# A change to a kernel

A Trainium2 kernel in Tile for eight cores. Each change is traced through the code before it is run; then its result is given, and at the end why.

## The reference

~~~python
import jax, jax.numpy as jnp
from jax import lax
import numpy as np
D_MODEL = 1024
BATCH = 1
SEQ = 1024
DEPTH = 1
HEAD_DIM = 64
FOX_HEADS = 8
DIL_GROUPS = ((128, 1), (512, 4), (2048, 16))
DIL_HEADS_PER_GROUP = 4
DIL_HEADS = DIL_HEADS_PER_GROUP * len(DIL_GROUPS)
D_FF = 4 * D_MODEL
ROPE_THETA = 500000.0
ROPE_DIM = HEAD_DIM // 4
Q_BLOCK = 128
EPS = 1e-6
NEG_INF = -1e30
FOX_W = FOX_HEADS * HEAD_DIM
DIL_W = DIL_HEADS * HEAD_DIM
DIL_OUT_W = DIL_HEADS_PER_GROUP * HEAD_DIM
IN_SPLIT_SIZES = (FOX_W, FOX_W, FOX_W, FOX_HEADS, DIL_W, DIL_W, DIL_W, D_MODEL, D_MODEL)
D_IN = sum(IN_SPLIT_SIZES)
kernel_name = 'hybrid_fox_dilated_gated_block'
def _rms_norm(x, g):
    xf = x.astype(jnp.float32)
    y = xf * lax.rsqrt(jnp.mean(xf * xf, axis=-1, keepdims=True) + EPS)
    return (y * g.astype(jnp.float32)).astype(x.dtype)
def _partial_rope(x, positions):
    half = ROPE_DIM // 2
    inv_freq = jnp.power(jnp.float32(ROPE_THETA), -jnp.arange(half, dtype=jnp.float32) * 2.0 / ROPE_DIM)
    ang = positions.astype(jnp.float32)[:, None] * inv_freq[None, :]
    cos = jnp.cos(ang)[None, :, None, :]
    sin = jnp.sin(ang)[None, :, None, :]
    xf = x.astype(jnp.float32)
    x1 = xf[..., :half]
    x2 = xf[..., half:ROPE_DIM]
    out = jnp.concatenate([x1 * cos - x2 * sin, x2 * cos + x1 * sin, xf[..., ROPE_DIM:]], axis=-1)
    return out.astype(x.dtype)
def _fox_attention(q, k, v, log_f):
    B, S, H, D = q.shape
    nb = S // Q_BLOCK
    scale = D ** -0.5
    F = jnp.cumsum(log_f, axis=1)
    F_k = jnp.transpose(F, (0, 2, 1))[:, :, None, :]
    k_pos = jnp.arange(S)
    q_blocks = jnp.swapaxes(q.reshape(B, nb, Q_BLOCK, H, D), 0, 1)
    F_blocks = jnp.swapaxes(F.reshape(B, nb, Q_BLOCK, H), 0, 1)
    def one_block(args):
        q_blk, F_blk, i = args
        s = jnp.einsum('bqhd,bkhd->bhqk', q_blk, k, preferred_element_type=jnp.float32) * scale
        s = s + jnp.transpose(F_blk, (0, 2, 1))[..., None] - F_k
        q_pos = i * Q_BLOCK + jnp.arange(Q_BLOCK)
        mask = k_pos[None, :] <= q_pos[:, None]
        s = jnp.where(mask[None, None], s, NEG_INF)
        p = jax.nn.softmax(s, axis=-1)
        return jnp.einsum('bhqk,bkhd->bqhd', p.astype(v.dtype), v)
    out = lax.map(one_block, (q_blocks, F_blocks, jnp.arange(nb)))
    return jnp.swapaxes(out, 0, 1).reshape(B, S, H, D)
def _dilated_group(q, k, v, window, dilation):
    B, S, H, D = q.shape
    L = S // dilation
    W = window // dilation
    blk = W
    Lp = -(-L // blk) * blk
    nb = Lp // blk
    N = B * dilation
    scale = D ** -0.5
    def to_sub(t):
        t = jnp.transpose(t.reshape(B, L, dilation, H, D), (0, 2, 1, 3, 4)).reshape(N, L, H, D)
        t = jnp.pad(t, ((0, 0), (0, Lp - L), (0, 0), (0, 0)))
        return t.reshape(N, nb, blk, H, D)
    def with_prev(t):
        prev = jnp.pad(t[:, :-1], ((0, 0), (1, 0), (0, 0), (0, 0), (0, 0)))
        return jnp.concatenate([prev, t], axis=2)
    qs = to_sub(q)
    k2 = with_prev(to_sub(k))
    v2 = with_prev(to_sub(v))
    s = jnp.einsum('nbqhd,nbkhd->nbhqk', qs, k2, preferred_element_type=jnp.float32) * scale
    a = jnp.arange(blk)
    kk = jnp.arange(2 * blk)
    bidx = jnp.arange(nb)
    diff = blk + a[:, None] - kk[None, :]
    key_idx = bidx[:, None] * blk - blk + kk[None, :]
    mask = ((diff >= 0) & (diff <= W))[None, :, :] & (key_idx >= 0)[:, None, :]
    s = jnp.where(mask[None, :, None], s, NEG_INF)
    m = jnp.max(s, axis=-1, keepdims=True)
    p = jnp.exp(s - m)
    denom = jnp.sum(p, axis=-1, keepdims=True)
    lse = (m + jnp.log(denom))[..., 0]
    out = jnp.einsum('nbhqk,nbkhd->nbqhd', (p / denom).astype(v.dtype), v2)
    out = out.reshape(N, Lp, H, D)[:, :L]
    out = jnp.transpose(out.reshape(B, dilation, L, H, D), (0, 2, 1, 3, 4)).reshape(B, S, H, D)
    lse = jnp.transpose(lse, (0, 1, 3, 2)).reshape(N, Lp, H)[:, :L]
    lse = jnp.transpose(lse.reshape(B, dilation, L, H), (0, 2, 1, 3)).reshape(B, S, H)
    return out, lse
def _dilated_mixture(q, k, v):
    outs, lses = [], []
    for g, (window, dilation) in enumerate(DIL_GROUPS):
        sl = slice(g * DIL_HEADS_PER_GROUP, (g + 1) * DIL_HEADS_PER_GROUP)
        o, lse = _dilated_group(q[:, :, sl], k[:, :, sl], v[:, :, sl], window, dilation)
        outs.append(o)
        lses.append(lse)
    outs = jnp.stack(outs, axis=0)
    alpha = jax.nn.softmax(jnp.stack(lses, axis=0), axis=0)
    return jnp.sum(alpha[..., None].astype(outs.dtype) * outs, axis=0)
def setup_float32(seed: int = 0) -> dict:
    key = jax.random.key(0)
    ks = jax.random.split(key, 12)
    f32 = jnp.float32
    def nrm(k, shape, fan_in):
        return jax.random.normal(k, shape, f32) * (fan_in ** -0.5)
    return {
        'x': jax.random.normal(ks[0], (BATCH, SEQ, D_MODEL), f32),
        'norm_attn_g': 1.0 + 0.02 * jax.random.normal(ks[1], (DEPTH, D_MODEL), f32),
        'w_in': nrm(ks[2], (DEPTH, D_MODEL, D_IN), D_MODEL),
        'b_forget': 2.0 + 0.5 * jax.random.normal(ks[3], (DEPTH, FOX_HEADS), f32),
        'w_branch_a': nrm(ks[4], (DEPTH, FOX_W, D_MODEL), FOX_W),
        'w_branch_b': nrm(ks[5], (DEPTH, DIL_OUT_W, D_MODEL), DIL_OUT_W),
        'w_out': nrm(ks[6], (DEPTH, D_MODEL, D_MODEL), D_MODEL),
        'norm_mlp_g': 1.0 + 0.02 * jax.random.normal(ks[7], (DEPTH, D_MODEL), f32),
        'w_up': nrm(ks[8], (DEPTH, D_MODEL, D_FF), D_MODEL),
        'w_down': nrm(ks[9], (DEPTH, D_FF, D_MODEL), D_FF),
        'norm_final_g': 1.0 + 0.02 * jax.random.normal(ks[10], (D_MODEL,), f32),
    }
def reference_float32(x, norm_attn_g, w_in, b_forget, w_branch_a, w_branch_b, w_out,
              norm_mlp_g, w_up, w_down, norm_final_g):
    B, S, _ = x.shape
    positions = jnp.arange(S)
    split_points = [int(v) for v in np.cumsum(IN_SPLIT_SIZES)[:-1]]
    for l in range(DEPTH):
        h = _rms_norm(x, norm_attn_g[l])
        proj = h @ w_in[l]
        qa, ka, va, fa, qb, kb, vb, ga, gb = jnp.split(proj, split_points, axis=-1)
        log_f = jax.nn.log_sigmoid(fa.astype(jnp.float32) + b_forget[l].astype(jnp.float32))
        oa = _fox_attention(qa.reshape(B, S, FOX_HEADS, HEAD_DIM),
                            ka.reshape(B, S, FOX_HEADS, HEAD_DIM),
                            va.reshape(B, S, FOX_HEADS, HEAD_DIM), log_f)
        qb = _partial_rope(qb.reshape(B, S, DIL_HEADS, HEAD_DIM), positions)
        kb = _partial_rope(kb.reshape(B, S, DIL_HEADS, HEAD_DIM), positions)
        ob = _dilated_mixture(qb, kb, vb.reshape(B, S, DIL_HEADS, HEAD_DIM))
        ya = oa.reshape(B, S, FOX_W) @ w_branch_a[l]
        yb = ob.reshape(B, S, DIL_OUT_W) @ w_branch_b[l]
        mixed = jax.nn.sigmoid(ga) * ya + jax.nn.sigmoid(gb) * yb
        x = x + mixed @ w_out[l]
        h = _rms_norm(x, norm_mlp_g[l])
        x = x + jnp.square(jax.nn.relu(h @ w_up[l])) @ w_down[l]
    return _rms_norm(x, norm_final_g)
_drawn_inputs = setup_float32
def setup_float32(seed=0):
    import zlib
    import numpy as np
    out = dict(_drawn_inputs(seed))
    spreads = {}
    factors = {'norm_attn_g': 6.822, 'norm_mlp_g': 8.932, 'norm_final_g': 8.483}
    for name, (base, spread) in spreads.items():
        noise = np.random.default_rng([zlib.crc32(name.encode()), seed]).standard_normal(out[name].shape)
        drawn = base * np.exp(spread * noise) if base else spread * noise
        out[name] = __import__('jax').numpy.asarray(drawn.astype(out[name].dtype))
    for name, factor in factors.items():
        out[name] = (out[name] * factor).astype(out[name].dtype)
    return out
def setup_inputs():
    return {k: jnp.asarray(v).astype(jnp.bfloat16) for k, v in setup_float32(0).items()}
def reference(**inputs):
    out = reference_float32(**{k: v.astype(jnp.float32) for k, v in inputs.items()})
    return jax.tree.map(lambda v: v.astype(jnp.bfloat16), out)
~~~

## The kernel

This version passes the check below.

~~~python
import numpy as np
import concourse.bass as bass
from concourse import mybir
F32 = mybir.dt.float32
BF16 = mybir.dt.bfloat16
F16 = mybir.dt.float16
ACT = mybir.ActivationFunctionType
ALU = mybir.AluOpType
AX = mybir.AxisListType
NEG = -1.0e30
EPS = 1e-6
NW = 15
GROUPS = [list(range(8))]
def input_shard_spec():
    return {"x": (None, ("core_a", "core_b", "hbm"), None)}
def _np_bf16():
    import ml_dtypes
    return ml_dtypes.bfloat16
def _tables():
    i = np.arange(128)
    tau = np.where(i < 64, 2 * i, 2 * (i - 64) + 1)
    m = np.arange(128)
    out = {}
    out["ident"] = np.eye(128)
    out["perm"] = np.eye(128)[:, tau]
    ok = tau[None, :] <= tau[:, None]
    out["fS"] = np.where(ok, 0, NEG)
    d = m[:, None] - m[None, :]
    g2 = [np.where((d % 8 == 0) & (d + 128 * j >= 0), 0, NEG) for j in (3, 2, 1, 0)]
    g1 = [np.where((d % 2 == 0) & (d + 128 * j >= 0) & (d + 128 * j <= 256), 0, NEG) for j in (0, 1, 2)]
    MS, MT = [], []
    for p in range(2):
        g0 = {}
        for e in (-1, 0, 1):
            diff = (2 * m + p)[:, None] - (128 * e + tau)[None, :]
            g0[e] = np.where((diff >= 0) & (diff <= 128), 0, NEG)
        blocks = g2 + [g0[0], g0[1], g1[0], g1[1], g0[-1], g1[2]]
        MS.append(np.concatenate(blocks, 1))
        MT.append(np.concatenate([b.T for b in blocks], 1))
    out["MS"] = np.stack(MS)
    out["MT"] = np.stack(MT)
    inv = np.power(np.float32(500000.0), -np.arange(8, dtype=np.float32) * 2.0 / 16)
    def cs(t):
        a = (t.astype(np.float32)[..., None] * inv).astype(np.float32)
        c, s_ = np.cos(a), np.sin(a)
        return np.concatenate([c, c, s_, s_], -1).astype(np.float32)
    ropeA = cs(128 * np.arange(8)[None, :] + tau[:, None]).reshape(128, 256)
    ropeB = np.stack([cs(2 * (128 * np.arange(4)[None, :] + m[:, None]) + p).reshape(128, 128) for p in range(2)])
    tri = (tau[:, None] <= tau[None, :]).astype(np.float32)
    return out, np.concatenate([tri, np.ones((128, 128), np.float32), ropeA], 1), ropeB
def kernel(tc, ins, outs):
    nc = tc.nc
    x = ins["x"]
    w_in = ins["w_in"][0].rearrange("(k p) c -> p k c", p=128)
    wa_d = ins["w_branch_a"][0].rearrange("(k p) c -> p k c", p=128)
    wb_d = ins["w_branch_b"][0].rearrange("(k p) c -> p k c", p=128)
    wo_d = ins["w_out"][0].rearrange("(k p) c -> p k c", p=128)
    wu_d = ins["w_up"][0].rearrange("(k p) c -> p k c", p=128)
    wd_d = ins["w_down"][0].rearrange("(k p) c -> p k c", p=128)
    out = outs[0]
    bf = _np_bf16()
    tabs, tri_np, ropeB_np = _tables()
    inl = {k: nc.inline_tensor(np.ascontiguousarray(v.astype(bf)), name="tb_" + k) for k, v in tabs.items()}
    inl_tri = nc.inline_tensor(np.ascontiguousarray(tri_np.astype(np.float32)), name="tb_tri")
    inl_rb = nc.inline_tensor(np.ascontiguousarray(ropeB_np), name="tb_ropeb")
    from contextlib import ExitStack
    st = ExitStack()
    with st:
        cst = st.enter_context(tc.sbuf_pool(name="cst", bufs=1))
        wk = st.enter_context(tc.sbuf_pool(name="wk", bufs=1))
        w8 = st.enter_context(tc.sbuf_pool(name="w8", bufs=NW))
        ps = st.enter_context(tc.psum_pool(name="ps", bufs=2))
        BUFS = {"s": 3, "t": 2, "v": 1, "m": 1, "g": 1}
        def P(tag, name, shape=(128, 512), dt=F32):
            return ps.tile(list(shape), dt, name=name, tag=tag, bufs=BUFS[tag])
        def slot(name, shape, dt=BF16):
            return w8.tile(list(shape), dt, name=name, tag="w")
        ld = nc.sync.dma_start
        st.enter_context(tc.manual_schedule())
        chain = []
        def after(ins, name):
            tc.add_manual_dep(ins.ins, name, mybir.DependencyInfo(mybir.DependencyClass.Sync, mybir.DependencyReason.DATA),
                              reason="pace")
        def bulk(out_, in_, gate=None, depth=5, p0=0, p1=4):
            n = max(1, out_.shape[1] // 4)
            for h in range(p0, min(p1, out_.shape[1] // n)):
                d = ld(out=out_[:, h * n:(h + 1) * n, :], in_=in_[:, h * n:(h + 1) * n, :])
                if len(chain) >= depth:
                    after(d, chain[-depth].ins.name)
                if gate is not None:
                    after(d, gate.ins.name)
                chain.append(d)
        nc.scalar.preload_act_table_set("natural_log_exp_and_others")
        wz = wk.tile([128, 512], BF16, name="wz", tag="rc", bufs=2)
        nc.vector.memset(wz[:], 0.0)
        def warm(n):
            for i in range(n):
                pz = P("t", "pz")
                nc.tensor.matmul(pz[:], wz[:, 0:128], wz[:], start=True, stop=True)
        warm(9)
        xo = cst.tile([128, 1024], BF16, name="xo")
        ld(out=xo[:], in_=x[0])
        perm = cst.tile([128, 128], BF16, name="perm")
        nc.scalar.dma_start(out=perm[:], in_=inl["perm"][:, :])
        ident = cst.tile([128, 128], BF16, name="ident")
        ld(out=ident[:], in_=inl["ident"][:, :])
        g1v = cst.tile([128, 8], BF16, name="g1v")
        nc.gpsimd.dma_start(out=g1v[:], in_=ins["norm_attn_g"][0].rearrange("(k p) -> p k", p=128))
        pid = nc.sync.partition_id()
        par = pid % 2
        hj = pid // 2
        f64 = pid * 64
        j64 = hj * 64
        QB, KB, VB = 1544, 2312, 3080
        GA = 3848
        WA = slot("WA", [128, 8, 336])
        WB = slot("WB", [128, 8, 448])
        def lw(t, c, off, n=64):
            ld(out=t[:, :, c:c + n], in_=w_in[:, :, bass.ds(off, n)], allow_slow_non_contiguous=True)
        lw(WA, 0, j64 + VB)
        lw(WA, 64, f64 + 1024)
        lw(WA, 128, j64 + KB)
        lw(WA, 192, pid + 1536, 1)
        bfor = cst.tile([128, 1], BF16, name="bfor")
        ld(out=bfor[:], in_=ins["b_forget"][0:1, bass.ds(pid, 1)].to_broadcast([128, 1]))
        hTa = slot("hTa", [128, 4096], F16)
        hTb = slot("hTb", [128, 4096], F16)
        hown = slot("hown", [128, 8, 512], F16)
        HC = [t[:, i * 2048:(i + 1) * 2048].rearrange("p (r f) -> p r f", r=8) for t in (hTa, hTb) for i in range(2)]
        def hk(k, r0, r1):
            return HC[k // 2][:, r0:r1, (k % 2) * 128:(k % 2 + 1) * 128]
        idh = cst.tile([128, 128], F16, name="idh")
        nhalf = cst.tile([128, 1], F32, name="nhalf")
        epsv = cst.tile([128, 1], F32, name="epsv")
        nc.vector.memset(nhalf[:], -0.5)
        nc.vector.memset(epsv[:], EPS)
        QK = cst.tile([128, 5632], F16, name="QK")
        qf, kf, k0 = QK[:, 0:1024], QK[:, 1024:2048], QK[:, 2048:3072]
        k1, k2 = QK[:, 3072:3584], QK[:, 3584:4096]
        qD = QK[:, 4096:5632].rearrange("p (g c) -> p g c", g=3)
        aA = cst.tile([128, 8, 216], F16, name="aA")
        aB = cst.tile([128, 4, 450], F16, name="aB")
        F4 = cst.tile([128, 8, 4], F16, name="F4")
        xrA = wk.tile([128, 8, 65], F32, name="xrA", tag="junk", bufs=2)
        xrB = wk.tile([128, 4, 5, 16], F32, name="xrB")
        zf = wk.tile([128, 8], F32, name="zf")
        one8 = wk.tile([128, 8], F32, name="one8")
        G = nc.gpsimd
        def memsets():
            G.memset(aA[:].rearrange("p r (a c) -> p r a c", a=3)[:, :, 0:2, 64:65], 1.0)
            G.memset(aB[:, :, 384:385], 1.0)
            G.memset(aB[:, :, 449:450], 1.0)
            G.memset(F4[:, :, 0:1], 64.0)
            G.memset(one8[:], 1.0)
        wd = []
        def load_wd(i, gate=None):
            n_, c = i // 4, i % 4
            t = slot("wd%d" % i, [128, 8, 512])
            bulk(t[:], wd_d[:, c * 8:(c + 1) * 8, n_ * 512:(n_ + 1) * 512], gate)
            wd.append(t)
        sq = wk.tile([128, 2], F32, name="sq")
        rs1 = wk.tile([128, 1], F32, name="rs1")
        junk = wk.tile([128, 1024], BF16, name="junk", tag="junk", bufs=2)
        jk0 = wk.tile([128, 1024], BF16, name="jk0", tag="junk", bufs=2)
        nc.scalar.activation(junk[:, 0:512], xo[:, 0:512], ACT.Square, accum_out=sq[:, 0:1])
        nc.vector.tensor_tensor_reduce(jk0[:, 0:512], xo[:, 512:1024], xo[:, 512:1024], 1.0, 0.0, ALU.mult, ALU.add, accum_out=sq[:, 1:2])
        nc.vector.tensor_scalar(sq[:, 1:2], sq[:, 1:2], 1.0 / 1024, EPS, ALU.mult, ALU.add)
        nc.scalar.activation(rs1[:], sq[:, 0:1], ACT.Ln, bias=sq[:, 1:2], scale=1.0 / 1024)
        nc.scalar.activation(rs1[:], rs1[:], ACT.Exp, scale=-0.5)
        g1f = cst.tile([128, 8], F32, name="g1f")
        nc.vector.tensor_copy(g1f[:], g1v[:])
        dg = wk.tile([128, 128], F16, name="dg")
        nc.vector.tensor_scalar(dg[:], perm[:], rs1[:], None, ALU.mult)
        hs_ = wk.tile([128, 8, 128], F16, name="hsend", tag="xt", bufs=3)
        px = [P("s", "px", (128, 4, 128)) for _ in range(2)]
        for k in (0, 1, 4, 5, 2, 3, 6, 7):
            nc.tensor.matmul(px[k // 4][:, k % 4, :], xo[:, k * 128:(k + 1) * 128], dg[:], start=True, stop=True)
        warm(14)
        for c in (0, 1):
            sent = nc.vector.tensor_tensor(hs_[:, 2 * c:2 * c + 2, :], px[0][:, 2 * c:2 * c + 2, :],
                                    g1f[:, 2 * c:2 * c + 2].unsqueeze(2).to_broadcast([128, 2, 128]), ALU.mult)
        for k in range(4, 8):
            nc.scalar.activation(hs_[:, k, :], px[1][:, k % 4, :], ACT.Copy, scale=g1f[:, k:k + 1])
        nc.vector.tensor_copy(idh[:], ident[:])
        nc.vector.memset(QK[64:128, :], 0.0)
        nc.vector.memset(QK[64:68, 0:1024], 64.0)
        nc.vector.memset(QK[64:65, 0:1024], 0.0)
        nc.vector.memset(QK[64:65, 2048:4096], 64.0)
        for c_, o_ in ((208, f64), (272, f64 + 512)):
            d = ld(out=WA[:, :, c_:c_ + 64], in_=w_in[:, :, bass.ds(o_, 64)], allow_slow_non_contiguous=True)
            after(d, sent.ins.name)
        fS = cst.tile([128, 128], BF16, name="fS")
        ld(out=fS[:], in_=inl["fS"][:, :])
        tri = cst.tile([128, 512], F32, name="tri")
        ld(out=tri[:, 0:256], in_=inl_tri[:, 0:256])
        wgb = slot("wgb", [128, 4096])
        wg = wgb[:, 0:2048].rearrange("p (k c) -> p k c", c=256)
        wb = wgb[:, 2048:4096].rearrange("p (k c) -> p k c", c=1024)
        def load_wg(gate):
            d = ld(out=wg[:], in_=w_in[:, :, bass.ds(pid * 256 + GA, 256)])
            after(d, gate.ins.name)
        pAs = [P(t, "pA", (128, 2, 193)) for t in ("s", "t", "v", "m")]
        pqs = [P(t, "pq", (128, 4, 128)) for t in ("t", "g")]
        def evacA(j, part):
            cp = nc.scalar.copy if j % 2 == 0 or part else nc.vector.tensor_copy
            R = slice(2 * j, 2 * j + 2)
            if part == 0:
                cp(xrA[:, R, :], pAs[j][:, :, 128:193])
            else:
                cp(aA[:, R, :].rearrange("p r (a c) -> p r a c", a=3)[:, :, :, 0:64], pAs[j][:, :, 0:192].rearrange("p r (a c) -> p r a c", a=3))
        def chunkA(c):
            first = None
            for R in range(8):
                for k in (2 * c, 2 * c + 1):
                    i_ = nc.tensor.matmul(pAs[R // 2][:, R % 2, :], hk(k, R, R + 1)[:, 0, :], WA[:, k, 0:193],
                                          start=(k == 0 and R % 2 == 0), stop=(k == 7 and R % 2 == 1))
                    first = first or i_
                if c == 3 and R % 2 == 1:
                    evacA(R // 2, 0)
                    if R < 7:
                        evacA(R // 2, 1)
            return first
        def chunkQ(c):
            for h in range(2):
                for k in (2 * c, 2 * c + 1):
                    nc.tensor.matmul(pqs[h][:], WA[:, k, 208:336], hk(k, 4 * h, 4 * h + 4), start=(k == 0), stop=(k == 7))
        def evacQK(h):
            q_ = pqs[h][:].rearrange("p r t -> p (r t)")
            nc.scalar.mul(qf[0:64, h * 512:(h + 1) * 512], q_[0:64, :], 0.125)
            nc.vector.tensor_copy(kf[0:64, h * 512:(h + 1) * 512], q_[64:128, :])
        pv = nc.gpsimd.partition_id() % 2
        with tc.collective(replica_groups=GROUPS, shared_outs=[hTa[:], hTb[:]], sems=4) as cc:
            sems = cc.sems
            for c in range(4):
                cc.remote_dma_broadcast_einops(HC[c], hs_[:, 2 * c:2 * c + 2, :].rearrange("p k t -> p (k t)"), remote_sem=sems[c],
                                               repeat="R p f -> S p R f")
            memsets()
            for c in range(4):
                cc.wait_inc(sems[c], 16, acquire=[HC[c]])
                G.tensor_copy(hown[:, 2 * c:2 * c + 2, :].rearrange("p k (r i) -> p r k i", i=64),
                              HC[c].rearrange("p r (k t) -> p r k t", k=2)[:, :, :, bass.ds(pv * 64, 64)])
                f_ = chunkA(c)
                if c == 0:
                    load_wg(f_)
            chunkQ(0)
            chunkQ(1)
            chunkQ(2)
        for i, o_ in enumerate((QB, QB + 256, QB + 512, KB + 256, KB + 512, VB + 256, VB + 512)):
            ld(out=WB[:, :, i * 64:(i + 1) * 64], in_=w_in[:, :, bass.ds(j64 + o_, 64)], allow_slow_non_contiguous=True)
        rB = cst.tile([128, 4, 32], F32, name="rB")
        ld(out=rB[:].rearrange("p a b -> p (a b)"), in_=inl_rb[bass.ds(par, 1), :, :].rearrange("o p c -> (o p) c"))
        ld(out=tri[:, 256:512], in_=inl_tri[:, 256:512])
        def rope(xr, cos, sin, o1, o2, shp, nm, lo, hi):
            A_ = wk.tile(shp, F32, name="rpA" + nm, tag="rpA")
            B_ = wk.tile(shp, F32, name="rpB" + nm, tag="rpB")
            G.tensor_tensor(A_[:], xr, cos, ALU.mult)
            G.tensor_tensor(B_[:], xr, sin, ALU.mult)
            G.tensor_tensor(o1, lo(A_), hi(B_), ALU.subtract)
            G.tensor_tensor(o2, hi(A_), lo(B_), ALU.add)
        def projB(b):
            pB = [None]
            def part(k0_, k1_):
                if k0_ == 0:
                    pB[0] = P("m" if b == 1 else "g", "pB")
                for k in range(k0_, k1_):
                    nc.tensor.matmul(pB[0][:, 0:448], hown[:, k, b * 128:(b + 1) * 128], WB[:, k, :], start=(k == 0), stop=(k == 7))
                if k1_ == 8:
                    nc.scalar.copy(aB[:, b, 0:384], pB[0][:, 0:384])
                    nc.scalar.copy(aB[:, b, 385:449], pB[0][:, 384:448])
                    nc.scalar.copy(xrB[:, b], pB[0][:, 0:320].rearrange("p (h d) -> p h d", d=64)[:, :, 0:16])
                    qk = aB[:, b, 0:320].rearrange("p (h d) -> p h d", d=64)
                    rope(xrB[:, b], rB[:, b, 0:16].unsqueeze(1).to_broadcast([128, 5, 16]),
                         rB[:, b, 16:32].unsqueeze(1).to_broadcast([128, 5, 16]),
                         qk[:, :, 0:8], qk[:, :, 8:16], [128, 5, 16], "b", lambda t: t[:, :, 0:8], lambda t: t[:, :, 8:16])
            return [lambda: part(0, 4), lambda: part(4, 8)]
        fillB = [projB(b) for b in range(4)]
        MS = cst.tile([128, 1280], BF16, name="MS")
        MT = cst.tile([128, 1280], BF16, name="MT")
        ld(out=MS[:], in_=inl["MS"][bass.ds(par, 1), :, :].rearrange("o p c -> (o p) c"))
        ld(out=MT[:], in_=inl["MT"][bass.ds(par, 1), :, :].rearrange("o p c -> (o p) c"))
        wa = slot("wa", [128, 4, 1024])
        bulk(wa[:], wa_d)
        bulk(wb, wb_d)
        wo = []
        for n_ in range(2):
            t = slot("wo%d" % n_, [128, 8, 512])
            bulk(t[:], wo_d[:, :, n_ * 512:(n_ + 1) * 512])
            wo.append(t)
        g2v = cst.tile([128, 8], BF16, name="g2v")
        ld(out=g2v[:], in_=ins["norm_mlp_g"][0].rearrange("(k p) -> p k", p=128))
        gfv = cst.tile([128, 1024], BF16, name="gfv")
        ld(out=gfv[:], in_=ins["norm_final_g"][:].unsqueeze(0).to_broadcast([128, 1024]))
        wu = []
        def load_wu(c, gate=None, depth=5, p0=0, p1=4):
            if p0 == 0:
                wu.append(slot("wu%d" % c, [128, 8, 512]))
            bulk(wu[c][:], wu_d[:, :, c * 512:(c + 1) * 512], gate, depth, p0, p1)
        for c in range(4):
            load_wu(c)
        load_wu(4, depth=3)
        load_wu(5, depth=3)
        load_wu(6, depth=3, p1=2)
        az = wk.tile([128, 8], F32, name="az")
        nc.vector.tensor_scalar(zf[:].unsqueeze(2), xrA[:, :, 64:65], bfor[:], None, ALU.add)
        nc.vector.tensor_scalar(az[:], zf[:], -1.0, None, ALU.mult)
        nc.vector.tensor_tensor(az[:], az[:], zf[:], ALU.min)
        nc.scalar.activation(az[:], az[:], ACT.Exp)
        nc.scalar.activation(az[:], az[:], ACT.Ln, bias=1.0)
        lf = wk.tile([128, 8], F32, name="lf")
        nc.vector.scalar_tensor_tensor(lf[:], zf[:], 0.0, az[:], ALU.min, ALU.subtract)
        cs = wk.tile([128, 8], F32, name="cs")
        nc.vector.tensor_tensor_scan(cs[:], one8[:], lf[:], 0.0, ALU.mult, ALU.add)
        nc.vector.tensor_tensor(cs[:], cs[:], lf[:], ALU.subtract)
        pF = P("s", "pF")
        nc.tensor.matmul(pF[:, 0:8], tri[:, 0:128], lf[:], start=True, stop=False)
        nc.tensor.matmul(pF[:, 0:8], tri[:, 128:256], cs[:], start=False, stop=True)
        nF = wk.tile([128, 8], F32, name="nF")
        nc.vector.tensor_scalar(nF[:], pF[:, 0:8], -1.0 / 64, None, ALU.mult)
        for i in range(3):
            nc.vector.tensor_copy(F4[:, :, 1 + i], nF[:])
            if i < 2:
                nc.vector.tensor_tensor(nF[:], nF[:], F4[:, :, 1 + i], ALU.subtract)
        chunkQ(3)
        evacA(3, 1)
        for h in range(2):
            evacQK(h)
        nc.scalar.preload_act_table_set("exp_and_others")
        rA = tri[:, 256:512].rearrange("p (r c) -> p r c", c=32)
        rope(xrA[:, :, 0:16], rA[:, :, 0:16], rA[:, :, 16:32], aA[:, :, 144:152], aA[:, :, 152:160], [128, 8, 16], "a",
             lambda t: t[:, :, 0:8], lambda t: t[:, :, 8:16])
        gS = cst.tile([128, 8, 256], F16, name="gS")
        def gates(a, h):
            pg = [None]
            def part(k0_, k1_):
                if k0_ == 0:
                    pg[0] = P("s" if a == 0 else "g", "pg")
                for k in range(k0_, k1_):
                    nc.tensor.matmul(pg[0][:].rearrange("p (s t) -> p s t", s=4), wg[:, k, a * 128:(a + 1) * 128], hk(k, 4 * h, 4 * h + 4), start=(k == 0), stop=(k == 7))
                if k1_ == 8:
                    nc.scalar.activation(gS[:, h * 4:h * 4 + 4, a * 128:(a + 1) * 128], pg[0][:].rearrange("p (s t) -> p s t", s=4), ACT.Tanh, scale=0.5)
            return [lambda: part(0, 4), lambda: part(4, 8)]
        fill = []
        for a in range(2):
            for h in range(2):
                fill += gates(a, h)
            if a == 0:
                for f in fillB:
                    fill += f
        def run_fill(n):
            for _ in range(min(n, len(fill))):
                fill.pop(0)()
        run_fill(1)
        for h in range(2):
            pr = P("v" if h else "t", "pr")
            for b in range(4):
                nc.tensor.matmul(pr[64:68, b * 128:(b + 1) * 128], F4[:, h * 4 + b, :], idh[:], start=True, stop=True)
            (nc.scalar.copy if h else nc.vector.tensor_copy)(kf[64:68, h * 512:(h + 1) * 512], pr[64:68, :])
        run_fill(1)
        def trK0():
            pt0 = P("t", "pt0", (128, 1024), F16)
            for R in range(8):
                nc.tensor.transpose(pt0[0:64, R * 128:(R + 1) * 128], aA[:, R, 144:208], idh[:])
            nc.vector.tensor_copy(k0[0:64, :], pt0[0:64, :])
        def trB1():
            pt1 = P("m", "pt1", (128, 1024), F16)
            pt3 = P("t", "pt3", (128, 1024), F16)
            for b in range(4):
                nc.tensor.transpose(pt1[:, b * 128:(b + 1) * 128], aB[:, b, 0:128], idh[:])
                nc.tensor.transpose(pt3[:, b * 128:(b + 1) * 128], aB[:, b, 128:256], idh[:])
            nc.scalar.mul(qD[0:64, 0, :], pt1[0:64, 0:512], 0.125)
            nc.scalar.mul(qD[0:64, 1, :], pt1[64:128, 0:512], 0.125)
            nc.vector.tensor_scalar(qD[0:64, 2, :], pt3[0:64, 0:512], 0.125, None, ALU.mult)
            nc.vector.tensor_copy(k1[0:64, :], pt3[64:128, 0:512])
        def trB2():
            pt2 = P("t", "pt2", (128, 1024), F16)
            for b in range(4):
                nc.tensor.transpose(pt2[0:64, b * 128:(b + 1) * 128], aB[:, b, 256:320], idh[:])
            nc.vector.tensor_copy(k2[0:64, :], pt2[0:64, 0:512])
        po_cur = {}
        oF = cst.tile([64, 1024], BF16, name="oF")
        oD = cst.tile([64, 512], BF16, name="oD")
        def neg_max(mx, ncol, c=-1.0, dt=F32):
            negm = wk.tile([128, 1], dt, name="negm", tag="negm", bufs=4)
            if ncol == 1:
                nc.vector.tensor_scalar(negm[:], mx[:, 0:1], c, None, ALU.mult)
            elif ncol == 2:
                nc.vector.tensor_scalar(negm[:], mx[:, 0:1], mx[:, 1:2], c, ALU.max, ALU.mult)
            else:
                nc.vector.tensor_scalar(mx[:, 0:1], mx[:, 0:1], mx[:, 1:2], None, ALU.max)
                nc.vector.tensor_scalar(negm[:], mx[:, 0:1], mx[:, 2:3], c, ALU.max, ALU.mult)
            return negm
        class Item:
            def t(self):
                n = self.n
                self.pT = wk.tile([128, 1024], BF16, name="pT", tag="pT", bufs=3)
                for c0 in range(0, n, 8):
                    e = min(c0 + 8, n)
                    pt = P("t", "pTt", (128, 1024), BF16)
                    for i in range(c0, e):
                        nc.tensor.transpose(pt[:, (i - c0) * 128:(i - c0 + 1) * 128], self.p[:, i * 128:(i + 1) * 128], ident[:])
                    nc.vector.tensor_copy(self.pT[:, c0 * 128:e * 128], pt[:, 0:(e - c0) * 128])
            def v(self):
                po = P("v", "po", (128, 65))
                n = self.n
                for i in range(n):
                    nc.tensor.matmul(po[:], self.pT[:, i * 128:(i + 1) * 128], self.val(i), start=(i == 0), stop=(i == n - 1))
                fin_o(po, self.ot, self.b)
        class Fox(Item):
            def __init__(self, b):
                self.b = b
                self.n = b + 1
                self.ot = otF
            def val(self, i):
                return aA[:, i, 72:137]
            def s(self):
                b = self.b
                n = 128 * (b + 1)
                mx = wk.tile([128, 4], F32, name="mx", tag="mx", bufs=4)
                ts = []
                for c0 in range(0, n, 512):
                    w_ = min(512, n - c0)
                    t = P("s", "sf")
                    last = c0 + w_ == n
                    nc.tensor.matmul(t[:, 0:w_], qf[:, b * 128:(b + 1) * 128], kf[:, c0:c0 + w_], start=True, stop=not last)
                    if last:
                        nc.tensor.matmul(t[:, w_ - 128:w_], ident[:], fS[:], start=False, stop=True)
                    nc.vector.reduce_max(mx[:, len(ts):len(ts) + 1], t[:, 0:w_], axis=AX.X)
                    ts.append((t, c0, w_))
                negm = neg_max(mx, len(ts))
                self.p = wk.tile([128, 1280], BF16, name="pq_", tag="pS", bufs=3)
                for t, c0, w_ in ts:
                    nc.scalar.activation(self.p[:, c0:c0 + w_], t[:, 0:w_], ACT.Exp, bias=negm[:])
        otF = wk.tile([128, 8, 64], BF16, name="otF")
        otD = wk.tile([128, 4, 64], BF16, name="otD")
        def fin_o(po, ot, b):
            rc = wk.tile([128, 1], F32, name="rc1", tag="rc1", bufs=4)
            nc.vector.reciprocal(rc[:], po[:, 64:65])
            nc.vector.tensor_scalar(ot[:, b, :], po[:, 0:64], rc[:], None, ALU.mult)
        def flip_o(ot, dst, b0, b1, tag="g"):
            pt = P(tag, "pto", (128, 1024), BF16)
            for b in range(b0, b1):
                nc.tensor.transpose(pt[0:64, (b - b0) * 128:(b - b0 + 1) * 128], ot[:, b, :], ident[:])
            nc.vector.tensor_copy(dst[:, b0 * 128:b1 * 128], pt[0:64, 0:(b1 - b0) * 128])
        class Dil:
            def __init__(self, b):
                self.b = b
                g2 = [(k2, (b - j) * 128, 2, aB[:, b - j, 385:450]) for j in range(b, -1, -1)]
                g0 = {e: (k0, (2 * b + e) * 128, 0, aA[:, 2 * b + e, 0:65]) for e in (-1, 0, 1) if 2 * b + e >= 0}
                g1 = {j: (k1, (b - j) * 128, 1, aB[:, b - j, 320:385]) for j in range(min(b, 2) + 1)}
                it = g2 + [g0[0], g0[1], g1[0]]
                if b >= 1:
                    it += [g1[1], g0[-1]]
                if b >= 2:
                    it += [g1[2]]
                self.it = it
                self.m0 = (3 - b) * 128
            def chunks(self):
                for c0 in range(0, len(self.it), 4):
                    yield c0, self.it[c0:c0 + 4]
            def s(self):
                b = self.b
                mx = wk.tile([128, 4], F32, name="mx", tag="mx", bufs=4)
                nb_ = 0
                for c0, its in self.chunks():
                    t = P("s", "sd")
                    w_ = 128 * len(its)
                    for i, (kk, ko, g, vv) in enumerate(its):
                        nc.tensor.matmul(t[:, i * 128:(i + 1) * 128], qD[:, g, b * 128:(b + 1) * 128], kk[:, ko:ko + 128], start=True, stop=True)
                    jk = wk.tile([128, 512], BF16, name="jk", tag="junk", bufs=2)
                    nc.vector.tensor_tensor_reduce(jk[:, 0:w_], t[:, 0:w_], MS[:, self.m0 + c0 * 128:self.m0 + c0 * 128 + w_], 1.0, -3.0e38,
                                                   ALU.add, ALU.max, accum_out=mx[:, nb_:nb_ + 1])
                    nb_ += 1
                self.negm = neg_max(mx, nb_, -1.0 / 64, F16)
            def m(self):
                pm = P("m", "pmD")
                nc.tensor.matmul(pm[64:65, 0:128], self.negm[:], idh[:], start=True, stop=True)
                nc.scalar.copy(qD[64:65, :, self.b * 128:(self.b + 1) * 128], pm[64:65, 0:128].unsqueeze(1).to_broadcast([1, 3, 128]))
            def t(self):
                b = self.b
                self.p = wk.tile([128, 1280], BF16, name="pD", tag="pS", bufs=3)
                for c0, its in self.chunks():
                    t = P("t" if c0 < 8 else "g", "sTd")
                    w_ = 128 * len(its)
                    for i, (kk, ko, g, vv) in enumerate(its):
                        mo = self.m0 + (c0 + i) * 128
                        nc.tensor.matmul(t[:, i * 128:(i + 1) * 128], kk[:, ko:ko + 128], qD[:, g, b * 128:(b + 1) * 128],
                                         start=True, stop=False)
                        nc.tensor.matmul(t[:, i * 128:(i + 1) * 128], ident[:], MT[:, mo:mo + 128], start=False, stop=True)
                    nc.scalar.activation(self.p[:, c0 * 128:c0 * 128 + w_], t[:, 0:w_], ACT.Exp)
            def v(self):
                b = self.b
                po = P("v", "poD", (128, 65))
                n = len(self.it)
                for i, (kk, ko, g, vv) in enumerate(self.it):
                    nc.tensor.matmul(po[:], self.p[:, i * 128:(i + 1) * 128], vv, start=(i == 0), stop=(i == n - 1))
                fin_o(po, otD, b)
        def a2a(dst, src):
            with tc.collective(replica_groups=GROUPS, shared_outs=[dst], sems=1) as cc:
                (recv,) = cc.sems
                cc.remote_dma_broadcast_einops(dst, src, remote_sem=recv, rearrange="R p S f -> S p R f")
                cc.wait_inc(recv, 16, acquire=[dst])
        gR = cst.tile([128, 8, 256], F16, name="gR")
        rF = cst.tile([64, 8, 128], BF16, name="rF")
        rD = cst.tile([64, 8, 64], BF16, name="rD")
        pkF = wk.tile([128, 4, 128], BF16, name="pkF")
        def pack_f():
            rFv = rF[:].rearrange("p (i a) f -> p i a f", a=2)
            nc.vector.tensor_copy(pkF[64:128], rFv[:, :, 1])
            nc.vector.tensor_copy(pkF[0:64], rFv[:, :, 0])
        items = [Fox(b) for b in range(8)] + [Dil(b) for b in (3, 2, 1, 0)]
        N_ = len(items)
        ys = []
        def ya_part(h):
            t = P("s", "ya", (128, 4, 128))
            for r in range(4):
                c = (h * 4 + r) * 128
                for k in range(4):
                    nc.tensor.matmul(t[:, r, :], wa[:, k, c:c + 128], pkF[:, k, :], start=(k == 0), stop=(k == 3))
            ys.append(t)
        id2 = cst.tile([128, 128], BF16, name="id2")
        G.tensor_scalar(id2[:], perm[:], 2.0, None, ALU.mult)
        pos = []
        def seeds():
            for h in range(2):
                t = P("t", "pw", (128, 4, 128))
                for r in range(4):
                    c = (h * 4 + r) * 128
                    nc.tensor.matmul(t[:, r, :], xo[:, c:c + 128], id2[:], start=(r == 0), stop=False)
                pos.append(t)
        pre = {4: trK0, 7: lambda: (trB2(), trB1()), 6: lambda: flip_o(otF, oF, 0, 4, "m"), 10: lambda: flip_o(otF, oF, 4, 8),
               }
        for i in range(N_ + 1):
            if 2 <= i < 10:
                items[i - 2].t()
            if i < N_:
                items[i].s()
            if i >= 9:
                items[i - 1].m()
            if i in pre:
                pre[i]()
            run_fill(2 if i < 4 else 1)
            if i == 12:
                ya_part(0)
            if i >= 2:
                items[i - 2].v()
            if i >= 9:
                items[i - 1].t()
            if i == 10:
                a2a(rF[:], oF[:].rearrange("p (s f) -> p s f", s=8))
            if i == 11:
                run_fill(99)
                a2a(gR[:], gS[:])
                pack_f()
        flip_o(otD, oD, 1, 4)
        items[N_ - 1].v()
        flip_o(otD, oD, 0, 1)
        a2a(rD[:], oD[:].rearrange("p (s f) -> p s f", s=8))
        ya_part(1)
        warm(3)
        m1 = wk.tile([128, 8, 128], BF16, name="m1", tag="xt", bufs=3)
        m2 = wk.tile([128, 8, 128], BF16, name="m2", tag="xt", bufs=3)
        mixT = wk.tile([128, 8, 128], BF16, name="mixT", tag="xt", bufs=3)
        pkD = wk.tile([128, 2, 128], BF16, name="pkD")
        rDv = rD[:].rearrange("p (i a w) f -> p i a w f", a=2, w=2)
        pkDv = pkD[:].rearrange("p i (w f) -> p i w f", w=2)
        def gate(dst, h, a, t):
            hs = slice(h * 4, h * 4 + 4)
            gv = gR[:].rearrange("p s (a t) -> p (s a) t", a=2)[:, a * 8 + h * 4:a * 8 + h * 4 + 4]
            nc.vector.scalar_tensor_tensor(dst[:, hs], gv, 1.0, t[:], ALU.add, ALU.mult)
        gate(m1, 0, 0, ys[0])
        for i in range(2):
            nc.scalar.copy(pkDv[0:64, i], rDv[:, i, 0])
            got = nc.vector.tensor_copy(pkDv[64:128, i], rDv[:, i, 1])
        gate(m1, 1, 0, ys[1])
        load_wu(6, got, p0=2)
        load_wu(7)
        for i in range(3):
            load_wd(i)
        for h in range(2):
            t = P("s", "yb", (128, 4, 128))
            for r in range(4):
                c = (h * 4 + r) * 128
                for k in range(2):
                    nc.tensor.matmul(t[:, r, :], wb[:, k, c:c + 128], pkD[:, k, :], start=(k == 0), stop=(k == 1))
            hs = slice(h * 4, h * 4 + 4)
            gate(m2, h, 1, t)
            nc.vector.tensor_tensor(mixT[:, hs], m1[:, hs], m2[:, hs], ALU.add)
        load_wd(3)
        seeds()
        for kh in range(2):
            for r in range(8):
                t = pos[r // 4]
                for k in range(kh * 4, kh * 4 + 4):
                    nc.tensor.matmul(t[:, r % 4, :], wo[r // 4][:, k, (r % 4) * 128:(r % 4 + 1) * 128], mixT[:, k, :], start=False, stop=(k == 7 and r % 4 == 3))
        x1g = wk.tile([128, 8, 128], BF16, name="x1g", tag="xt", bufs=3)
        x1h = wk.tile([128, 8, 128], F16, name="x1h", tag="xt", bufs=3)
        g2h = cst.tile([128, 8], F32, name="g2h")
        nc.vector.tensor_scalar(g2h[:], g2v[:], 0.5, None, ALU.mult)
        for h in range(2):
            hs = slice(h * 4, h * 4 + 4)
            nc.vector.tensor_tensor(x1g[:, hs], pos[h][:], g2h[:, hs].unsqueeze(2).to_broadcast([128, 4, 128]), ALU.mult)
            nc.scalar.mul(x1h[:, hs], pos[h][:], 0.5)
        for i in range(4, 7):
            load_wd(i)
        uT = slot("uT", [128, 32, 128])
        x1t = wk.tile([128, 1024], F32, name="x1t", tag="f4", bufs=2)
        ss2 = wk.tile([128, 1], F32, name="ss2")
        r2 = wk.tile([128, 1], F32, name="r2")
        pus = {}
        def up(c, k0_, k1_):
            if k0_ == 0:
                pus[c] = P("s", "pu", (128, 4, 128))
            for f in range(4):
                for k in range(k0_, k1_):
                    nc.tensor.matmul(pus[c][:, f, :], wu[c][:, k, f * 128:(f + 1) * 128], x1g[:, k, :], start=(f == 0 and k == 0), stop=(f == 3 and k == 7))
        up(0, 0, 4)
        up(1, 0, 4)
        for c in range(8):
            up(c, 4 if c < 2 else 0, 8)
            pu = pus[c]
            ur = wk.tile([128, 4, 128], F32, name="ur", tag="rc", bufs=2)
            nc.scalar.activation(ur[:], pu[:], ACT.Relu)
            nc.vector.tensor_tensor(uT[:, c * 4:c * 4 + 4, :], ur[:], ur[:], ALU.mult)
            if c == 1:
                load_wd(7)
                pt = P("g", "ptx", (128, 1024), F16)
                for r in range(8):
                    nc.tensor.transpose(pt[:, r * 128:(r + 1) * 128], x1h[:, r, :], idh[:])
                nc.vector.tensor_copy(x1t[:], pt[:])
                junk = wk.tile([128, 1024], BF16, name="junk", tag="junk", bufs=2)
                nc.scalar.activation(junk[:], x1t[:], ACT.Square, accum_out=ss2[:])
                nc.vector.tensor_scalar(ss2[:], ss2[:], 1.0 / 1024, EPS, ALU.mult, ALU.add)
                nc.vector.reciprocal(r2[:], ss2[:])
        ally0 = slot("ally0", [128, 8, 512])
        ally1 = slot("ally1", [128, 8, 512])
        rall = cst.tile([128, 8, 1], F32, name="rall")
        ss3 = wk.tile([128, 3], F32, name="ss3")
        r3 = wk.tile([128, 1], F32, name="r3")
        sd = wk.tile([128, 1024], BF16, name="sd", tag="xt", bufs=3)
        x2 = wk.tile([128, 1024], F32, name="x2", tag="f4", bufs=2)
        pieces = [(0, 512), (512, 384), (896, 128)]
        a1 = ally1[:].rearrange("p r c -> p (r c)")
        dsts = [ally0[:], a1[:, 0:3072].rearrange("p (r c) -> p r c", r=8), a1[:, 3072:4096].rearrange("p (r c) -> p r c", r=8)]
        nc.scalar.preload_act_table_set("natural_log_exp_and_others")
        with tc.collective(replica_groups=GROUPS, shared_outs=[ally0[:], ally1[:], rall[:]], sems=4) as cc:
            sems = cc.sems
            for j, (c0, w_) in enumerate(pieces):
                pd = P("t", "pd")
                for f in range(32):
                    t = wd[(c0 // 512) * 4 + f // 8]
                    nc.tensor.matmul(pd[:, 0:w_], uT[:, f, :], t[:, f % 8, c0 % 512:c0 % 512 + w_], start=(f == 0), stop=(f == 31))
                nc.vector.scalar_tensor_tensor(x2[:, c0:c0 + w_], pd[:, 0:w_], r2[:], x1t[:, c0:c0 + w_], ALU.mult, ALU.add)
                junk = wk.tile([128, 1024], BF16, name="junk", tag="junk", bufs=2)
                nc.scalar.activation(junk[:, 0:w_], x2[:, c0:c0 + w_], ACT.Square, accum_out=ss3[:, j:j + 1])
                nc.vector.tensor_tensor(sd[:, c0:c0 + w_], x2[:, c0:c0 + w_], gfv[:, c0:c0 + w_], ALU.mult)
                if j == 1:
                    nc.vector.tensor_scalar(ss3[:, 0:1], ss3[:, 0:1], ss3[:, 1:2], 1.0 / 1024, ALU.add, ALU.mult)
                    nc.vector.tensor_scalar(ss3[:, 0:1], ss3[:, 0:1], EPS, None, ALU.add)
                if j == 2:
                    nc.scalar.activation(r3[:], ss3[:, 2:3], ACT.Ln, bias=ss3[:, 0:1], scale=1.0 / 1024)
                    nc.scalar.activation(r3[:], r3[:], ACT.Exp, scale=-0.5)
                cc.remote_dma_broadcast_einops(dsts[j], sd[:, c0:c0 + w_], remote_sem=sems[j], repeat="R p f -> S p R f")
            cc.remote_dma_broadcast_einops(rall[:], r3[:], remote_sem=sems[3], repeat="R p f -> S p R f")
            for j in range(3):
                cc.wait_inc(sems[j], 16, acquire=[dsts[j]])
            cc.wait_inc(sems[3], 16, acquire=[rall[:]])
        ov = out[0].rearrange("(s i w) d -> w i s d", i=64, w=2)
        ys = [slot("y0", [128, 4, 1024]), slot("y1", [128, 4, 1024])]
        done = 0
        for R in range(8):
            y = ys[R // 4][:, R % 4, :]
            rs = rall[:, R, :]
            nc.vector.tensor_scalar(y[:, 0:512], ally0[:, R, :], rs, None, ALU.mult)
            nc.scalar.activation(y[:, 512:896], dsts[1][:, R, :], ACT.Copy, scale=rs)
            nc.vector.tensor_scalar(y[:, 896:1024], dsts[2][:, R, :], rs, None, ALU.mult)
            if R in (0, 1, 3, 5, 7):
                for w in range(2):
                    q = nc.gpsimd.dma_start if w else ld
                    for c in ((0, 512), (512, 1024)) if R == 0 else ((0, 1024),):
                        q(out=ov[w][:, done:R + 1, c[0]:c[1]], in_=ys[R // 4][w * 64:(w + 1) * 64, done % 4:R % 4 + 1, c[0]:c[1]])
                done = R + 1
~~~

## The check

Each version is built for the chip and then run in the instruction-level simulator with its race detector on. The run must end, and the outputs must be finite and agree with the reference within bounds. A version can fail by a data race, a semaphore race, a deadlock, NaN or inf, wrong values, a read of memory that it has not written, or a refusal by the build. The simulator fills memory that was never written with NaN and refuses most reads of bytes that still belong to an earlier tile. Tile gives a tile its slot at its first write; tiles of one tag take their slots in the order in which the code first writes them, while other ready work may be reordered; a deadlock over slots is found when the kernel is built.

## Change 1, to the kernel above

~~~diff
--- before.py
+++ after.py
@@ -36,7 +36,7 @@
             g0[e] = np.where((diff >= 0) & (diff <= 128), 0, NEG)
         blocks = g2 + [g0[0], g0[1], g1[0], g1[1], g0[-1], g1[2]]
         MS.append(np.concatenate(blocks, 1))
-        MT.append(np.concatenate([b.T for b in blocks], 1))
+        MT.append(np.where(np.concatenate([b.T for b in blocks], 1) < 0, 0.0, 1.0e30))
     out["MS"] = np.stack(MS)
     out["MT"] = np.stack(MT)
     inv = np.power(np.float32(500000.0), -np.arange(8, dtype=np.float32) * 2.0 / 16)
@@ -140,7 +140,7 @@
         qD = QK[:, 4096:5632].rearrange("p (g c) -> p g c", g=3)
         aA = cst.tile([128, 8, 216], F16, name="aA")
         aB = cst.tile([128, 4, 450], F16, name="aB")
-        F4 = cst.tile([128, 8, 4], F16, name="F4")
+        F4 = wk.tile([128, 8, 128], F16, name="F4", tag="xt", bufs=3)
         xrA = wk.tile([128, 8, 65], F32, name="xrA", tag="junk", bufs=2)
         xrB = wk.tile([128, 4, 5, 16], F32, name="xrB")
         zf = wk.tile([128, 8], F32, name="zf")
@@ -150,7 +150,8 @@
             G.memset(aA[:].rearrange("p r (a c) -> p r a c", a=3)[:, :, 0:2, 64:65], 1.0)
             G.memset(aB[:, :, 384:385], 1.0)
             G.memset(aB[:, :, 449:450], 1.0)
-            G.memset(F4[:, :, 0:1], 64.0)
+            G.memset(F4[:], 0.0)
+            G.memset(F4[:, :, 64:65], 64.0)
             G.memset(one8[:], 1.0)
         wd = []
         def load_wd(i, gate=None):
@@ -317,9 +318,9 @@
         nF = wk.tile([128, 8], F32, name="nF")
         nc.vector.tensor_scalar(nF[:], pF[:, 0:8], -1.0 / 64, None, ALU.mult)
         for i in range(3):
-            nc.vector.tensor_copy(F4[:, :, 1 + i], nF[:])
+            nc.vector.tensor_copy(F4[:, :, 65 + i], nF[:])
             if i < 2:
-                nc.vector.tensor_tensor(nF[:], nF[:], F4[:, :, 1 + i], ALU.subtract)
+                nc.vector.tensor_tensor(nF[:], nF[:], F4[:, :, 65 + i], ALU.subtract)
         chunkQ(3)
         evacA(3, 1)
         for h in range(2):
@@ -353,14 +354,14 @@
         for h in range(2):
             pr = P("v" if h else "t", "pr")
             for b in range(4):
-                nc.tensor.matmul(pr[64:68, b * 128:(b + 1) * 128], F4[:, h * 4 + b, :], idh[:], start=True, stop=True)
+                nc.tensor.matmul(pr[:, b * 128:(b + 1) * 128], F4[:, h * 4 + b, :], idh[:], start=True, stop=True)
             (nc.scalar.copy if h else nc.vector.tensor_copy)(kf[64:68, h * 512:(h + 1) * 512], pr[64:68, :])
         run_fill(1)
         def trK0():
             pt0 = P("t", "pt0", (128, 1024), F16)
             for R in range(8):
-                nc.tensor.transpose(pt0[0:64, R * 128:(R + 1) * 128], aA[:, R, 144:208], idh[:])
-            nc.vector.tensor_copy(k0[0:64, :], pt0[0:64, :])
+                nc.tensor.transpose(pt0[:, R * 128:(R + 1) * 128], aA[:, R, 80:208], idh[:])
+            nc.vector.tensor_copy(k0[0:64, :], pt0[64:128, :])
         def trB1():
             pt1 = P("m", "pt1", (128, 1024), F16)
             pt3 = P("t", "pt3", (128, 1024), F16)
@@ -374,8 +375,8 @@
         def trB2():
             pt2 = P("t", "pt2", (128, 1024), F16)
             for b in range(4):
-                nc.tensor.transpose(pt2[0:64, b * 128:(b + 1) * 128], aB[:, b, 256:320], idh[:])
-            nc.vector.tensor_copy(k2[0:64, :], pt2[0:64, 0:512])
+                nc.tensor.transpose(pt2[:, b * 128:(b + 1) * 128], aB[:, b, 192:320], idh[:])
+            nc.vector.tensor_copy(k2[0:64, :], pt2[64:128, 0:512])
         po_cur = {}
         oF = cst.tile([64, 1024], BF16, name="oF")
         oD = cst.tile([64, 512], BF16, name="oD")
@@ -438,9 +439,12 @@
             nc.vector.tensor_scalar(ot[:, b, :], po[:, 0:64], rc[:], None, ALU.mult)
         def flip_o(ot, dst, b0, b1, tag="g"):
             pt = P(tag, "pto", (128, 1024), BF16)
-            for b in range(b0, b1):
-                nc.tensor.transpose(pt[0:64, (b - b0) * 128:(b - b0 + 1) * 128], ot[:, b, :], ident[:])
-            nc.vector.tensor_copy(dst[:, b0 * 128:b1 * 128], pt[0:64, 0:(b1 - b0) * 128])
+            dv = dst.rearrange("p (b a t) -> p b a t", a=2, t=128)[:, b0 // 2:b1 // 2]
+            ptv = pt[:, 0:(b1 - b0) * 64].rearrange("p (b t) -> p b t", t=128)
+            for b in range(b0, b1, 2):
+                nc.tensor.transpose(ptv[:, (b - b0) // 2], ot[:, b:b + 2, :], ident[:])
+            nc.vector.tensor_copy(dv[:, :, 0], ptv[0:64])
+            (nc.vector.tensor_copy if b1 - b0 > 2 else nc.scalar.copy)(dv[:, :, 1], ptv[64:128])
         class Dil:
             def __init__(self, b):
                 self.b = b
@@ -473,7 +477,7 @@
                 self.negm = neg_max(mx, nb_, -1.0 / 64, F16)
             def m(self):
                 pm = P("m", "pmD")
-                nc.tensor.matmul(pm[64:65, 0:128], self.negm[:], idh[:], start=True, stop=True)
+                nc.tensor.matmul(pm[:, 0:128], self.negm[:].to_broadcast([128, 128]), idh[:], start=True, stop=True)
                 nc.scalar.copy(qD[64:65, :, self.b * 128:(self.b + 1) * 128], pm[64:65, 0:128].unsqueeze(1).to_broadcast([1, 3, 128]))
             def t(self):
                 b = self.b
@@ -482,11 +486,12 @@
                     t = P("t" if c0 < 8 else "g", "sTd")
                     w_ = 128 * len(its)
                     for i, (kk, ko, g, vv) in enumerate(its):
-                        mo = self.m0 + (c0 + i) * 128
                         nc.tensor.matmul(t[:, i * 128:(i + 1) * 128], kk[:, ko:ko + 128], qD[:, g, b * 128:(b + 1) * 128],
-                                         start=True, stop=False)
-                        nc.tensor.matmul(t[:, i * 128:(i + 1) * 128], ident[:], MT[:, mo:mo + 128], start=False, stop=True)
-                    nc.scalar.activation(self.p[:, c0 * 128:c0 * 128 + w_], t[:, 0:w_], ACT.Exp)
+                                         start=True, stop=True)
+                    pc = self.p[:, c0 * 128:c0 * 128 + w_]
+                    mo = self.m0 + c0 * 128
+                    nc.scalar.activation(pc, t[:, 0:w_], ACT.Exp)
+                    nc.vector.tensor_tensor(pc, pc, MT[:, mo:mo + w_], ALU.min)
             def v(self):
                 b = self.b
                 po = P("v", "poD", (128, 65))
@@ -527,7 +532,7 @@
                     c = (h * 4 + r) * 128
                     nc.tensor.matmul(t[:, r, :], xo[:, c:c + 128], id2[:], start=(r == 0), stop=False)
                 pos.append(t)
-        pre = {4: trK0, 7: lambda: (trB2(), trB1()), 6: lambda: flip_o(otF, oF, 0, 4, "m"), 10: lambda: flip_o(otF, oF, 4, 8),
+        pre = {4: trK0, 7: lambda: (trB2(), trB1()), 6: lambda: flip_o(otF, oF[:], 0, 4, "m"), 10: lambda: flip_o(otF, oF[:], 4, 8),
                }
         for i in range(N_ + 1):
             if 2 <= i < 10:
@@ -551,9 +556,9 @@
                 run_fill(99)
                 a2a(gR[:], gS[:])
                 pack_f()
-        flip_o(otD, oD, 1, 4)
+        flip_o(otD, oD[:], 2, 4)
         items[N_ - 1].v()
-        flip_o(otD, oD, 0, 1)
+        flip_o(otD, oD[:], 0, 2)
         a2a(rD[:], oD[:].rearrange("p (s f) -> p s f", s=8))
         ya_part(1)
         warm(3)
~~~

### Trace

1. Hunks in order.
 - `MT` becomes 0 where masked and 1e30 where allowed.
 - `F4` moves from `cst` [128,8,4] to `wk` [128,8,128], tag "xt", bufs=3.
 - `memsets` zeroes all of `F4`, then sets column 64 to 64.
 - The F pieces go to columns 65 to 67.
 - The `pr` matmul writes all 128 partitions.
 - `trK0` transposes `aA[:, R, 80:208]` and copies out `pt0[64:128]`.
 - `trB2` transposes `aB[:, b, 192:320]` and copies out partitions 64:128.
 - `flip_o` transposes two blocks at once and takes an AP as `dst`.
 - `Dil.m` broadcasts `negm` to 128 columns.
 - `Dil.t` drops the mask matmul and applies `ALU.min` with `MT` after Exp.
 - The calls pass `oF[:]` and `oD[:]`; the tail flips are (2,4) and (0,2).

2. "xt" slots. First writes come in the order `hs_`, `F4`, `m1`, `m2`, `mixT`, `x1g`, `x1h`, `sd`. With three slots these take 0, 1, 2, 0, 1, 2, 0, 1. `m2` waits for the sends of `hs_`, long finished. `mixT` waits for the last `F4` read, the `pr` matmuls. `x1g` waits for `m1`, last read by the h=1 add, and its write comes after that add. `x1h` waits for `m2`, and `sd` for `mixT`, read by the `wo` matmuls. No later tile has to be written before the tile whose slot it takes can be freed, so there is no cycle. `F4` is 8*128*2 = 2048 bytes, the size the tag already has.

3. Does the wider `F4` keep its rows? Output row m of `F4[:, r, :].T @ idh` is column m of `F4`. Row 64 is 64, rows 65 to 67 are the three pieces, and the others are zero. `kf[64:68]` reads `pr[64:68]`, as before. Every `F4` byte is written by `G.memset(F4[:], 0.0)` before the matmul. Each `pr` group is a single start/stop matmul, so the cleared bits of its bank cost nothing. Closed.

4. `trB2`: `aB` columns 0:384 are filled by `nc.scalar.copy(aB[:, b, 0:384], ...)`, so 192:320 is fully written. Columns 256:320 land on partitions 64 to 127, and the copy reads `pt2[64:128, 0:512]`. Right data, no unwritten byte.

5. `trK0`: is `aA[:, R, 80:208]` fully written? `aA` is [128, 8, 216], viewed as a=3 blocks of c=72. `evacA` writes `[:, :, :, 0:64]`, that is columns 0:64, 72:136 and 144:208. The memset writes `[:, :, 0:2, 64:65]`, columns 64 and 136. `rope` writes 144:160 again. Columns 65 to 71, 137 to 143 and 208 to 215 have no writer. The old slice 144:208 was whole. The new slice 80:208 takes in 137 to 143, seven columns for each R: at R=0, at R=4 and at R=7 alike. `aA` sits in a bufs=1 pool with its own tag, and no line puts other data there.

6. Where do those values go? Column 80+m becomes row m of `pt0`, so 137 to 143 become rows 57 to 63. The copy takes `pt0[64:128]`, which is columns 144:208, the right keys. The bad values therefore do not reach `k0`. The PE instruction nevertheless has never-written SBUF among its inputs, which the simulator holds as NaN, and it writes NaN into PSUM. The check names a read of unwritten memory as a failure in itself. This happens on every schedule.

7. `flip_o`: for (0,4), `ptv` is 256 columns, two groups of 128. `ot[:, 0:2, :]` gives 128 columns; rows 0:64 are block 0 and rows 64:128 block 1, placed by `dv[:, :, 0]` and `dv[:, :, 1]`. For (4,8), `dv` covers pairs 2 and 3. In the tail, flip (2,4) needs Dil(2) and Dil(3), whose `v` ran at i=11 and i=10. Flip (0,2) needs Dil(1), at i=12, and Dil(0), from `items[N_ - 1].v()`. All are in place. In the two-block form VectorE reads partitions 0:64 and ScalarE 64:128 of one bank; the PSUM page of the Trainium skill says different quadrants of a bank may be accessed together.

8. `Dil.m`: the stationary operand has step 0 over 128 columns, so every row of `pm` equals negm, and row 64 is copied as before. `negm` is a written F16 [128,1].

9. `Dil.t`: does the missing additive mask harm the exponent? `negm` comes from the masked maximum, so masked scores may exceed it. With the norm gain 6.822, scores have a spread near 46, and token 0 may see only itself, so differences above 88 are likely. Exp may then give inf in `self.p`. `min(inf, 0)` is 0, while allowed entries are about 1 at most and stay below 1e30, so the values that `v` reads are finite and right. The index `mo = m0 + c0*128` covers the same columns as the old per-block one. The in-place bf16 op names the same addresses, and `v` reads after it. An intermediate inf is a second, later risk, at i=9 onward against i=4 for `trK0`.

10. Weighing. Slots, indices and values hold, and the outputs would probably be right. The riskiest new access is `aA[:, R, 80:208]`: no line writes columns 137 to 143, and `trK0` meets them on every schedule, before the Exp overflow. A pass remains possible because the NaN rows are discarded. The forecast is a failure by a read of never-written memory.

Verdict before the run: it reads memory that it has not written, or goes out of bounds (chance of passing: 36 in 100).

### Result

The version produced NaN or inf.

~~~text
concourse.bass_interp.WorkerFailure: Worker process crashed during simulation: 1 (exit code 1), 2 (exit code 1), 5 (exit code 1), 6 (exit code 1), 8 (exit code 1)
Worker 1 raised bass_rust.NonfiniteError: dt.float32@sTd_951_set:[[512, 128], [1, 512]]_acted has 1 nonfinite elements, 0.00152587890625%
(The other workers' errors are in this exception's `raised`, and on stderr.)
~~~

## Trying a fix

Step 9 found this fault and ranked it second: tile `sTd_951` in `Dil.t` has 1 nonfinite element in its activated float32 output, and that intermediate inf is itself refused. Flooring with `MT` must precede Exp; NEG where masked makes the same `ALU.min` do so.

~~~diff
--- before.py
+++ after.py
@@ -37,5 +37,5 @@
         blocks = g2 + [g0[0], g0[1], g1[0], g1[1], g0[-1], g1[2]]
         MS.append(np.concatenate(blocks, 1))
-        MT.append(np.where(np.concatenate([b.T for b in blocks], 1) < 0, 0.0, 1.0e30))
+        MT.append(np.where(np.concatenate([b.T for b in blocks], 1) < 0, NEG, 1.0e30))
     out["MS"] = np.stack(MS)
     out["MT"] = np.stack(MT)
@@ -491,6 +491,6 @@
                     pc = self.p[:, c0 * 128:c0 * 128 + w_]
                     mo = self.m0 + c0 * 128
+                    nc.vector.tensor_tensor(t[:, 0:w_], t[:, 0:w_], MT[:, mo:mo + w_], ALU.min)
                     nc.scalar.activation(pc, t[:, 0:w_], ACT.Exp)
-                    nc.vector.tensor_tensor(pc, pc, MT[:, mo:mo + w_], ALU.min)
             def v(self):
                 b = self.b
~~~

Masked scores become -1e30 and Exp makes them 0; allowed scores pass the 1e30 bound unchanged and lie near or below 0. The in-place write is float32 with one PSUM input, and Tile orders it between the matmuls and Exp. No tile or byte is added. The unwritten columns 137 to 143 remain, but the TensorE queue had passed `trK0` before `sTd_951`, so they weigh little. The tail pair flips are untested. Chance of passing: 88 in 100.

The patched version passed the check.

The pass confirms that bounding the scores before Exp removes the inf; the patched version was not run on a chip. The word "Flooring" above is wrong: `ALU.min` with `MT` caps the scores from above. It cures the fault and keeps the mask matmuls out. It gives up the bf16 minimum in SBUF for one on the float32 PSUM tile, which now stands between the matmuls and Exp. The two hunks ran only together, with the tail flips (2,4) and (0,2).

## Why change 1 failed

The check tests the activation's own result, before any later instruction can replace it; that rule comes from the message. Before the change, the matmul of `ident` with `MT` added -1e30 to every masked score before Exp, so only allowed scores, near or below 0, decided its range.

In the changed code masked entries become `min(inf, 0)` = 0 before `v` reads them, and allowed ones stay near 1 or less. On a chip (not run) the overflow would by this code be discarded, and only the checker objects.

The trace in hindsight. The forecast was wrong: step 10 ranked an unwritten read first. Step 9 had the real cause but called it "a second, later risk".

Step 6 is right that the check's text lists a read of unwritten memory as a failure, and that `trK0` makes this read on every schedule. What it implies, that this read fails the version, is false here. The patched version keeps `aA[:, R, 80:208]`, with columns 137 to 143 unwritten, and passes; those columns land in rows 57 to 63 of `pt0`, which nothing reads. Step 10's forecast of a failure at that read falls with it, although `trK0` does meet those columns "before the Exp overflow".

The patched version also keeps the changes to `F4`, `flip_o`, `trB2` and `Dil.m`, and passes with them. Step 9's spread of 46 recounts as 6.822² ≈ 46.5.

To carry over. When an additive mask before an exponential is replaced by a clamp after it, check whether masked scores can exceed the maximum that was subtracted by enough to overflow the exponential (about 88 in float32), because the simulator tests the activation's own result for inf before the clamp runs.
